# A change to a kernel

A Trainium2 kernel in Tile for eight cores. Each change is traced through the code before it is run; then its result is given, and at the end why.

## The inputs

From the reference program:

~~~python
D_MODEL = 2048
BATCH = 1
SEQ = 128
DEPTH = 1
DEC_BATCH = 1
DEC_SEQ = 512
PAST_LEN = 256
GRID_W = 64
HEAD_DIM = 128
ATTN_WIDTH = D_MODEL // 2
NA_HEADS = ATTN_WIDTH // HEAD_DIM
POOL_WIDTH = D_MODEL - ATTN_WIDTH
POOL_GROUPS = 4
POOL_GROUP_WIDTH = POOL_WIDTH // POOL_GROUPS
POOL_WINDOWS = (2, 4, 8, 16)
MIX_WIDTH = ATTN_WIDTH + POOL_WIDTH
IN_WIDTH = 3 * ATTN_WIDTH + POOL_WIDTH
WIN_R_MAX = 8
WIN_C = 16
STRIP_C = 2 * WIN_C
Q_BLOCK = 128
D_FF = ((8 * D_MODEL + 3 * 256 - 1) // (3 * 256)) * 256
EPS = 1e-6
NEG = -1e30
kernel_name = "hybrid_natten_poolmix_flow_step"
_drawn_inputs = setup_float32
def setup_float32(seed: int = 0) -> dict:
    key = jax.random.key(0)
    ks = jax.random.split(key, 24)
    f32 = jnp.float32
    def nrm(k, shape, scale):
        return jax.random.normal(k, shape, f32) * scale
    def gain(k, shape):
        return 1.0 + 0.05 * jax.random.normal(k, shape, f32)
    return {
        "x_prompt": nrm(ks[0], (BATCH, SEQ, D_MODEL), 1.0),
        "x_sample": nrm(ks[1], (DEC_BATCH, DEC_SEQ, D_MODEL), 1.0),
        "cache_k": nrm(ks[2], (DEC_BATCH, DEPTH, PAST_LEN, NA_HEADS, HEAD_DIM), 1.0),
        "cache_v": nrm(ks[3], (DEC_BATCH, DEPTH, PAST_LEN, NA_HEADS, HEAD_DIM), 1.0),
        "c": nrm(ks[4], (DEC_BATCH, D_MODEL), 1.0),
        "c_ctx": nrm(ks[5], (D_MODEL,), 1.0),
        "w_ada": nrm(ks[6], (DEPTH, D_MODEL, 6 * D_MODEL), 0.5 * D_MODEL ** -0.5),
        "b_ada": nrm(ks[7], (DEPTH, 6 * D_MODEL), 0.02),
        "norm1_g": gain(ks[8], (DEPTH, D_MODEL)),
        "w_in": nrm(ks[9], (DEPTH, D_MODEL, IN_WIDTH), D_MODEL ** -0.5),
        "q_norm_g": gain(ks[10], (DEPTH, HEAD_DIM)),
        "k_norm_g": gain(ks[11], (DEPTH, HEAD_DIM)),
        "rpb": nrm(ks[12], (DEPTH, NA_HEADS, 2 * WIN_R_MAX - 1, 2 * WIN_C - 1), 0.1),
        "w_pool": nrm(ks[13], (DEPTH, POOL_GROUPS, POOL_GROUP_WIDTH, POOL_GROUP_WIDTH), POOL_GROUP_WIDTH ** -0.5),
        "pool_scale": gain(ks[14], (DEPTH, POOL_WIDTH)),
        "out_norm_attn_g": gain(ks[15], (DEPTH, ATTN_WIDTH)),
        "out_norm_pool_g": gain(ks[16], (DEPTH, POOL_WIDTH)),
        "w_out": nrm(ks[17], (DEPTH, MIX_WIDTH, D_MODEL), MIX_WIDTH ** -0.5),
        "norm2_g": gain(ks[18], (DEPTH, D_MODEL)),
        "w_gate": nrm(ks[19], (DEPTH, D_MODEL, D_FF), D_MODEL ** -0.5),
        "w_up": nrm(ks[20], (DEPTH, D_MODEL, D_FF), D_MODEL ** -0.5),
        "w_down": nrm(ks[21], (DEPTH, D_FF, D_MODEL), D_FF ** -0.5),
    }
def setup_float32(seed=0):
    import zlib
    import numpy as np
    out = dict(_drawn_inputs(seed))
    spreads = {}
    factors = {'q_norm_g': 7.568,
     'rpb': 7.637,
     'pool_scale': 5.6,
     'out_norm_attn_g': 5.533,
     'out_norm_pool_g': 5.673,
     'norm2_g': 4.224}
    for name, (base, spread) in spreads.items():
        noise = np.random.default_rng([zlib.crc32(name.encode()), seed]).standard_normal(out[name].shape)
        drawn = base * np.exp(spread * noise) if base else spread * noise
        out[name] = __import__('jax').numpy.asarray(drawn.astype(out[name].dtype))
    for name, factor in factors.items():
        out[name] = (out[name] * factor).astype(out[name].dtype)
    return out
def setup_inputs():
    return {k: jnp.asarray(v).astype(jnp.bfloat16) for k, v in setup_float32(0).items()}
~~~

## The kernel

This version passes the check below. Parts that the changes do not touch are left out, as marked.

~~~python
import numpy as np
import ml_dtypes
import concourse.bass as bass
import concourse.tile as tile
from concourse import mybir
BF = mybir.dt.bfloat16
F32 = mybir.dt.float32
AF = mybir.ActivationFunctionType
OP = mybir.AluOpType
AX = mybir.AxisListType
GROUPS = [list(range(8))]
EIGHT = ("core_a", "core_b", "hbm")
K = 1024
# ... lines 14 to 16 left out
P3 = 90 * K
# ... lines 18 to 20 left out
CHUNKS = ([4, 0, 1], [2, 3])
# ... lines 22 to 56 left out
        rows.append(np.concatenate([s[0], s[1], s[2], s[3], p], axis=1))
# ... lines 58 to 70 left out
def kernel(tc: tile.TileContext, ins: dict, outs: list) -> None:
    nc = tc.nc
    V, S, G, PE, SP = nc.vector, nc.scalar, nc.gpsimd, nc.tensor, nc.sync
# ... lines 74 to 85 left out
    with (
        tc.sbuf_pool(name="arena", bufs=1) as ar,
        tc.sbuf_pool(name="keep", bufs=1) as kp,
        tc.psum_pool(name="psum", bufs=1) as pp,
    ):
        def at(off, shape, dt, name, bufs=1):
            return ar.tile(shape, dt, name=name, tag=name, offset=off, bufs=bufs)
        def small(shape, dt, name, bufs=1):
            return kp.tile(shape, dt, name=name, tag=name, bufs=bufs)
        def ps_big():
            return pp.tile([128, 1024], F32, name="ps_s", tag="s", bufs=2)
        def ps_po():
            return pp.tile([128, 512], F32, name="ps_po", tag="po", bufs=1)
        def ps_fill():
            return pp.tile([128, 512], F32, name="ps_fill", tag="fill", bufs=2)
        def ps_tp(shape=(128, 1024), dt=BF):
            return pp.tile(list(shape), dt, name="ps_tp", tag="tp", bufs=1)
        def gather(dst, src, stream):
            dst, src = dst.bitcast(F32), src.bitcast(F32)
            with tc.collective(replica_groups=GROUPS, shared_outs=[dst], sems=1, stream=stream) as cc:
                inc = cc.remote_dma_broadcast_einops(
# ... lines 107 to 112 stand in the diff
        S.dma_start(vecA[16:32, :], ins["c_ctx"][:].rearrange("(k p) -> k p", p=128))
        cst = small([128, 800], BF, "cst")
        G.dma_start(cst[:], consts[:])
        ident = cst[:, 0:128]
        jrev = cst[:, 128:256]
        mk = cst[0:16, 256:544]
        identf = cst[:, 544:800].bitcast(F32)
        G.dma_start(vecA[32:48, :], ins["norm1_g"][:].rearrange("o (k p) -> (o k) p", p=128))
        pid = nc.partition_id()
        x80 = at(P4, [80, 2048], BF, "x80")
        SP.dma_start(x80[0:64, :], ins["x_sample"][0][bass.ds(pid * 64, 64), :])
        SP.dma_start(x80[64:80, :], ins["x_prompt"][0][bass.ds(pid * 16, 16), :])
# ... lines 125 to 133 left out
        mhalf = small([128, 4], F32, "mhalf")
        V.memset(mhalf[:], -0.5)
        onesf = small([128, 128], F32, "onesf")
# ... lines 137 to 145 stand in the diff
            if j not in ada:
                ada[j] = at(P3, [128, 16, 256], BF, "ada", bufs=4)
            for h in (0, 1) if half is None else (half,):
                it = SP.dma_start(
                    ada[j][:, h * 8:h * 8 + 8, :], wada[:, h * 8:h * 8 + 8, bass.ds(pid * 256 + j * 2048, 256)])
            return it
# ... lines 152 to 155 left out
        vecB = small([12, 128], BF, "vecB")
        vecC = small([7, 128], BF, "vecC")
        G.dma_start(
            vecB[0:12, :],
            ins["b_ada"][:].rearrange("o (j r t p) -> (o j) r t p", j=6, r=8, t=2)[:, bass.ds(pid, 1), :, :],
        )
        G.dma_start(vecC[0:2, :], ins["norm2_g"][:].rearrange("o (t p) -> (o t) p", p=128))
        for i, n in enumerate(["out_norm_attn_g", "pool_scale", "out_norm_pool_g", "q_norm_g", "k_norm_g"]):
            G.dma_start(vecC[2 + i:3 + i, :], ins[n][:])
        winu = ins["w_in"][:].rearrange("o (k p) n -> (o p) k n", p=128)
        w_qkv = at(P2, [128, 16, 384], BF, "w_qkv")
        w_u = at(P2 + 12 * K, [128, 16, 256], BF, "w_u")
        winq = ins["w_in"][:].rearrange("o (k p) (j n) -> (o p) k j n", p=128, j=4)
        def load_qkv(a, b):
            for j in range(3):
                SP.dma_start(w_qkv[:, a:b, j * 128:(j + 1) * 128],
                             winq[:, a:b, j, bass.ds(pid * 128, 128)])
        def gate(ap, src, eng=None):
            s3 = src.unsqueeze(2).to_broadcast(list(ap.shape)) if len(ap.shape) == 3 else src
            (V if eng is None else eng).tensor_copy(ap, s3)
# ... lines 176 to 182 stand in the diff
        V.tensor_scalar(ce[:], cT[:, 0:32], -80.0, None, OP.max)
        S.activation(ce[:], ce[:], AF.Exp, scale=-1.0)
        V.tensor_scalar(ce[:], ce[:], 1.0, None, OP.add)
# ... lines 186 to 193 left out
        xn = at(P4 + 4 * K, [80, 2048], BF, "xn")
        r1 = small([80, 1], F32, "r1")
        S.activation(xn[:], x80[:], AF.Square, scale=2048.0 ** -0.5, accum_out=r1[:])
        rsqrt(r1[:])
        V.tensor_scalar(xn[:], x80[:], r1[:, 0:1], None, OP.mult)
        payA = at(P4 + 10 * K + 768, [128, 16, 48], BF, "payA")
        payB = at(P4 + 9 * K + 512, [128, 514], BF, "payB")
        payBv = payB[:, 0:512].rearrange("p (k f) -> p k f", f=32)
        for half in range(2):
# ... lines 203 to 209 stand in the diff
            S.activation(payA[:, ks, 32:48], tv[:, :, 64:80], AF.Copy)
            V.tensor_copy(payBv[:, ks, :], tv[:, :, 32:64])
        hA = at(P4 + 12 * K + 512, [128, 8, 768], BF, "hA")
        hB = at(P4, [128, 8, 514], BF, "hB")
# ... lines 214 to 221 stand in the diff
        adaS = small([128, 6, 2, 2], F32, "adaS")
        def ada_mm(*js, ps=None, prior=None, pe_prior=None):
            ps = ps_fill() if ps is None else ps
# ... lines 225 to 231 stand in the diff
            a, n = min(js), len(js)
            it = V.tensor_tensor(
# ... lines 234 to 236 left out
            if prior is not None:
                after(it, prior)
        ada_mm(1, 0)
        ev1 = small([128, 8, 8], F32, "ev1")
        gather(ev1[:], adaS[:, 0:2, :, :].rearrange("p j t c -> p (j t c)"), "e1")
        wt = small([128, 128], BF, "junk", bufs=2)
# ... lines 243 to 251 stand in the diff
        psop = small([128, 1], F32, "psop")
        psr = small([128, 1], F32, "psr")
# ... lines 254 to 261 left out
        gate(w_qkv[0:1, 2:16, 0:384:128], adaS[0:1, 0, 0, 0:1])
        for (a, b) in ((2, 4), (4, 8), (8, 12), (12, 16)):
# ... lines 264 to 270 stand in the diff
            if eng is V:
                last["V"] = V.tensor_scalar(dst, src, scl, sft, OP.mult, OP.add)
            else:
                last["S"] = S.activation(dst, src, AF.Identity, scale=scl, bias=sft)
# ... lines 275 to 277 left out
        def hview(t, k):
            return hM[:, k, t * 128:(t + 1) * 128]
        qT = at(P5 + 20 * K, [128, 5, 128], BF, "qT")
        kT = at(P5 + 20 * K + 1280, [128, 5, 128], BF, "kT")
        vt = at(P5 + 20 * K + 2560, [128, 5, 128], BF, "vt")
        PG = [(4,), (0, 1), (2, 3)]
        pay_p = [small([128, 130 * len(g)], BF, "pay_p%d" % i) for i, g in enumerate(PG)]
        pay_kv = small([128, 258], BF, "pay_kv")
        def qkv_post(t, ps):
            junk = small([128, 128], BF, "junk", bufs=2)
            st = small([128, 2], F32, "st", bufs=2)
            i0 = S.activation(junk[:], ps[:, 0:128], AF.Square, scale=128.0 ** -0.5, accum_out=st[:, 0:1])
            after(i0, last["S"])
            S.activation(junk[:], ps[:, 128:256], AF.Square, scale=128.0 ** -0.5, accum_out=st[:, 1:2])
            rsqrt(st[:])
            qk = at(P5 + 24 * K, [128, 256], BF, "qk", bufs=2)
            i1 = V.tensor_tensor(qk[:].rearrange("p (j f) -> p j f", j=2),
                                 ps[:, 0:256].rearrange("p (j f) -> p j f", j=2),
                                 st[:].unsqueeze(2).to_broadcast([128, 2, 128]), OP.mult)
# ... lines 297 to 304 stand in the diff
                V.tensor_tensor(pay_kv[:, 0:128], qk[:, 128:256], kgb[:], OP.mult)
                V.tensor_copy(pay_kv[:, 128:256], vt[:, 4, :])
        pqs = ps_big()
        pq = {4: pqs[:, 0:512], 0: pqs[:, 512:1024], 1: ps_po()}
        for k in range(16):
            modulate(hM[:, k, 512:640].rearrange("p (r c) -> p r c", c=16), hA4[:, :, k, 32:48], k, 1, S)
            modulate_pair(hA4, k, 0, V)
            if k == 14:
# ... lines 313 to 319 stand in the diff
        kgb = small([128, 128], BF, "kgb")
        kg_ap = ins["k_norm_g"][:]
        gate(w_u[0:1, 0:16:8, 0:1], hM[0:1, 15, 0:1])
        for h in range(2):
            SP.dma_start(
# ... lines 325 to 327 left out
        gate(kgb[0:1, 0:1], hM[0:1, 15, 0:1])
        SP.dma_start(kgb[:], bass.AP(kg_ap.tensor, 0, [[0, 128], [1, 128]]))
        ck = at(P5 + 28 * K, [128, 2, 128], BF, "ck")
        gate(ck[0:1, 0, 0:1], hM[0:1, 15, 0:1])
        SP.dma_start(ck[:], ins["cache_k"][:].rearrange("a b (t p) h d -> (a b p) t (h d)", p=128))
        wp = small([128, 2, 128], BF, "wp")
        gate(wp[0:1, 0, 0:1], hM[0:1, 15, 0:1])
        SP.dma_start(wp[:], ins["w_pool"][:].rearrange("a b (t p) e -> (a b p) t e", p=128))
        cv = at(P5 + 28 * K + 512, [128, 2, 128], BF, "cv")
        gate(cv[0:1, 0, 0:1], hM[0:1, 15, 0:1])
# ... lines 338 to 340 left out
        band = at(P5 + 8 * K, [128, 2176], BF, "band")
# ... lines 342 to 344 left out
        wg = at(0, [128, 16, 704], BF, "wg")
# ... lines 346 to 353 left out
        def load_late():
            row_store(0, 2)
            order = [last["row"]]
            for t in (4, 0, 1):
                if t == 4:
                    order.append(SP.dma_start(xs[:, t, :], ins["x_prompt"][0][:, bass.ds(pid * 256, 256)]))
                else:
                    order.append(load_xs(t))
            order.append(row_load(0))
            for a, b in zip(order, order[1:]):
                after(b, a)
        def load_xs(t):
            return SP.dma_start(xs[:, t, :], xs_view[:, t * 16:(t + 1) * 16, bass.ds(pid * 256, 256)])
        pqB = ps_big()
        pq2 = {2: pqB[:, 0:512], 3: pqB[:, 512:1024]}
        for t in (4, 0, 1):
            qkv_post(t, pq[t])
        wuT = at(P4, [128, 2, 2048], BF, "wuT")
        w_c = at(P4 + 10 * K + 512, [128, 16, 128], BF, "w_c")
        def wu_T(g, k0):
# ... lines 374 to 380 stand in the diff
            src = tp[:].rearrange("p (c f) -> p c f", c=2)
            if g % 2 == 0:
                V.tensor_copy(wuT[:, :, 512 * g:512 * g + 512], src)
            else:
                S.activation(wuT[:, :, 512 * g:512 * g + 512], src, AF.Copy)
            return it
        def make_wc(g):
            ps = ps_fill()
# ... lines 389 to 395 stand in the diff
                S.activation(dst, ps[:], AF.Copy)
            else:
# ... lines 398 to 404 stand in the diff
            if k in (7, 9, 12, 14):
                last["T", k + 1] = wu_T((7, 9, 12, 14).index(k), k)
# ... lines 407 to 413 stand in the diff
        wu = at(22 * K, [128, 16, 704], BF, "wu")
        usrc = ins["w_up"][:].rearrange("o (k p) n -> (o p) k n", p=128)
        def load_gu(a, b, src=None, which=(0, 1)):
            for (w, d) in [((wg, gsrc), (wu, usrc))[i] for i in which]:
                if src is not None:
                    gate(w[0:1, 0, a:a + src.shape[-1]], src)
                SP.dma_start(w[:, :, a:b], d[:, :, a:b])
        rowg = small([128, 2, 2, 256], F32, "rowg")
        def row_store(gi, j):
            for c in range(2):
                last["row"] = SP.dma_start(row_d[gi][c:c + 1, :].rearrange("o (t p) -> (o p) t", p=128), adaS[:, j, :, c])
        def row_load(gi):
            return SP.dma_start(rowg[:, gi, :, :].rearrange("p c f -> p (c f)"),
# ... lines 427 to 434 left out
        def attention(t):
            for _ in attention_steps(t):
                pass
        def attention_steps(t, order=()):
            order = dict(order)
            def step(n, inst):
                if n in order:
                    after(inst, last[order[n]])
# ... lines 443 to 469 stand in the diff
            nm = small([128, 2], F32, "nm", bufs=2)
            it = V.tensor_reduce(nm[:, 0:1], ps[:, 0:n], AX.X, OP.max, negate=True)
            if t in (2, 3):
                after(it, last["vseq"])
            p = at(P5 + 15 * K, [128, 640], BF, "p", bufs=2)
            S.activation(p[:, 0:n], ps[:, 0:n], AF.Exp, bias=nm[:, 0:1], accum_out=nm[:, 1:2])
            yield
            it = V.reciprocal(nm[:, 1:2], nm[:, 1:2])
            if t in (2, 3):
                after(it, last["vseq"])
            V.tensor_scalar(p[:, 0:n], p[:, 0:n], nm[:, 1:2], None, OP.mult)
# ... lines 481 to 487 stand in the diff
            V.tensor_copy(pT[:, 0:n], tp[:, 0:n])
            yield
            po = ps_po()
            for i in range(nt):
                if i * 128 < nloc:
# ... lines 493 to 499 stand in the diff
            ch = 0 if t in CHUNKS[0] else 1
            i = CHUNKS[ch].index(t)
            pay = pay_a1 if ch else pay_a[t]
            po_ = i * 128 if ch else 0
            S.activation(pay[:, po_:po_ + 128], po[:, 0:128], AF.Copy, scale=vb[:, 14:15])
            sq = small([128, 128], BF, "sq", bufs=2)
# ... lines 506 to 512 stand in the diff
        evp = [at(P4, [128, 8, 130], BF, "evp0"), at(P4 + 2080, [128, 8, 260], BF, "evp1"),
               at(P4 + 6240, [128, 8, 260], BF, "evp2")]
        y0 = at(P5 + 12 * K + 512, [128, 5, 128], BF, "y0")
# ... lines 516 to 522 stand in the diff
        NEIGH = {0: (0, 1, 3), 1: (0, 1, 2), 2: (1, 3, 2), 3: (0, 3, 2)}
        sqp = at(P5 + 25 * K, [128, 640], BF, "sqp")
        def pool(g):
            toks = PG[g]
            n = len(toks) * 128
            ps = ps_fill() if g else ps_big()
# ... lines 529 to 538 stand in the diff
            S.activation(sqp[:, o:o + n], ps[:, 0:n], AF.Square, scale=psr[:, 0:1])
            V.tensor_scalar(pay[:, 0:n], ps[:, 0:n], psop[:, 0:1], None, OP.mult)
            yield
            if g == 0:
                pst, c0 = ps, 512
            else:
                if g == 1:
# ... lines 546 to 552 stand in the diff
            yield
        attention(4)
# ... lines 555 to 566 left out
        next(pl[0])
        y_tile(1)
        next(pl[0])
        y_tile(3)
        y_tile(2)
        next(pl[1])
        next(pl[2])
        next(pl[1])
        next(pl[2])
# ... lines 576 to 582 stand in the diff
        def vseq(inst):
            if "vseq" in last:
                after(inst, last["vseq"])
            last["vseq"] = inst
        def rms(ev, name, late=False):
            n = ev.shape[1]
            rr = small([128, 3], F32, name, bufs=3)
            vseq(V.tensor_reduce(rr[:, 0:n], ev, AX.X, OP.add))
            rsqrt(rr[:, 0:n], late=late)
            return rr
        def rank_sums(ev):
# ... lines 594 to 602 stand in the diff
                                        OP.mult, OP.mult))
            vseq(V.tensor_tensor(x1[:, t, :], ta[:], xs[:, t, :], OP.add))
        def pool_tile(ch, i, rP):
            return pool_tile_b(ch, i, *pool_tile_a(ch, i, rP))
        def pool_tile_a(ch, i, rP):
# ... lines 608 to 616 stand in the diff
            x1b = small([128, 256], BF, "x1b", bufs=2)
            vseq(V.tensor_tensor(x1b[:], tb[:], x1[:, t, :], OP.add))
            return tb, x1b
        def pool_tile_b(ch, i, tb, x1b):
            t = CHUNKS[ch][i]
# ... lines 622 to 628 stand in the diff
            S.activation(pay3[t][:, 0:128], tp[:, 0:128], AF.Copy, scale=s2[:, 0, cnd:cnd + 1])
            S.activation(pay3[t][:, 129:257], tp[:, 128:256], AF.Copy, scale=s2[:, 1, cnd:cnd + 1])
            gather(ev3[ch][:, i], pay3[t][:], "e3%d" % t)
            return t, tb
# ... lines 633 to 641 stand in the diff
        SP.dma_start(wg[:, 8:16, 0:256], gsrc[:, 8:16, 0:256])
# ... lines 643 to 648 stand in the diff
        attn_tile(0, 0, rA4[:, 0:1])
        tile4 = pool_tile_a(0, 0, rP4[:, 0:1])
        rA0 = rms_att0(1, 3)
        ada_mm(4, 3, prior=last["vseq"], pe_prior=last["pm", 4])
# ... lines 653 to 655 left out
        for t in (1, 2, 3):
            V.memset(pay3[t][:, 128:258:129], 0.0)
        for t, cnd in ((4, 1), (0, 0)):
# ... lines 659 to 688 stand in the diff
            rA1 = rms(rank_sums(eva[1][:, :, 256:260]), "rA", late=True)
# ... lines 690 to 696 stand in the diff
            SP.dma_start(outs[2][0, 0].rearrange("t h d -> t (h d)"), ev_kv[:, :, 0:128])
            SP.dma_start(outs[3][0, 0].rearrange("t h d -> t (h d)"), ev_kv[:, :, 128:256])
            dsrc = ins["w_down"][:].rearrange("o (r f) n -> (o r) f n", r=8)
            gate(wd[0:1, :, 0:6:5, 0:1].rearrange("p r t n -> p r (t n)"), pay3[3][0:1, 258:260].bitcast(F32))
            for r in range(8):
                SP.dma_start(wd[:, r, 0:5, :], dsrc[r, 0:640, :].rearrange("(t p) n -> p t n", p=128))
# ... lines 703 to 708 stand in the diff
            [at(P4, [128, 8, 3, 256], BF, "arB0"), at(P4 + 12 * K + 256, [128, 8, 3, 256], BF, "arB1")],
        ]
# ... lines 711 to 716 stand in the diff
            W = nt * w1
            r2 = small([128, 3], F32, "r2", bufs=2)
            red = V.tensor_reduce(
                r2[:, 0:nt], ev3[ch][:, :, :, 258:260].bitcast(F32).rearrange("p i r o -> p i (r o)"),
                AX.X, OP.add)
            if ch == 1:
                tc.add_manual_dep(red.ins, mark.ins.name, mybir.DependencyInfo(
                    mybir.DependencyClass.NoSync, mybir.DependencyReason.DATA), reason="engine order")
            rsqrt(r2[:, 0:nt], late=ch == 1)
            rb = None
# ... lines 727 to 733 stand in the diff
                            wh = at(44 * K, [128, 16, 128], BF, "wh")
# ... lines 735 to 741 stand in the diff
                        gp, up = ps[0:64, 0:512], ps[64:128, 0:512]
# ... lines 743 to 759 stand in the diff
                    if ch == 0:
                        V.tensor_copy(bgu[0:m, ft, 0, :], gp[:, 128:258:129])
                        V.tensor_copy(bgu[0:m, ft, 1, :], up[:, 128:258:129])
                    g1 = at(P3 + 24 * K, [128, 384], F32, "g1", bufs=2)
                    u1 = at(P3 + 27 * K, [128, 384], F32, "u1", bufs=2)
                    sg = at(P3 + 30 * K, [128, 384], BF, "sg", bufs=2)
                    for (d1, src, rr) in ((g1, gp, rb[0:m, 0:n]), (u1, up, rbu[:, 0:n])):
# ... lines 767 to 769 left out
                    spans = ((0, 128, 0), (128, 384, 1)) if ch == 0 else ((0, 256, 1),)
                    for (a, b, cnd) in spans:
                        sa = S.activation(sg[0:m, a:b], g1[0:m, a:b], AF.Silu, bias=bgu[0:m, ft, 0, cnd:cnd + 1])
                        stt = V.scalar_tensor_tensor(
                            aw[ch][0:m, ft, a:b],
                            u1[0:m, a:b], bgu[0:m, ft, 1, cnd:cnd + 1], sg[0:m, a:b], OP.add, OP.mult)
                    if ch == 0 and ft == 0:
                        ada[5] = at(P3, [128, 16, 256], BF, "ada", bufs=4)
# ... lines 778 to 784 stand in the diff
                        mark = stt
                        ada_mm(5)
                        row_store(1, 5)
                        row_load(1)
                    if ch == 0 and ft == 2:
                        mark0 = (stt, sa)
                dst = arv[ch][grp]
                gather(dst[:].rearrange("p r t f -> p r (t f)"),
                       aw[ch][:, 3 * grp:3 * grp + 3, :].rearrange("p t f -> p (t f)"), "e4%d%d" % (ch, grp))
        nt_last = len(CHUNKS[1]) - 1
        ys_view = outs[1][0].rearrange("(r c) d -> r c d", c=64)
        for ch, toks in enumerate(CHUNKS):
            for i, t in enumerate(toks):
                cnd = 1 if t == 4 else 0
                final = ch == 1 and i == nt_last
                halves = ((0, 128), (128, 256)) if final else ((0, 256),)
                if not final:
                    fo = small([128, 256], BF, "fo", bufs=2)
                fin = at((ch * 3 + i) * 4 * K, [128, 8, 256], BF, "fin%d" % t)
# ... lines 804 to 807 left out
                for hi, (a, b) in enumerate(halves):
                    pd = ps_po() if (i + hi) % 2 == 0 else ps_fill()
                    pd2 = ps_big()
                    w = b - a
# ... lines 812 to 818 stand in the diff
                    tz = small([128, 256], F32, "ta", bufs=2)
                    V.tensor_tensor(tz[:, a:b], pd2[:, 0:w], rowg[:, 1, cnd, a:b], OP.mult)
# ... lines 821 to 827 stand in the diff
                    if final:
                        foh, finh = small([128, 256], BF, "fo", bufs=2)[:, 0:128], fin[:, :, a:b]
                    else:
                        foh, finh = fo[:], fin[:]
                    V.tensor_tensor(foh, ty[:, a:b], x1[:, t, a:b], OP.add)
                    gather(finh, foh, "e5%d%d" % (t, hi))
                SP.dma_start(dst3, fin[:])
~~~

## The check

Each version is built for the chip and then run in the instruction-level simulator with its race detector on. The run must end, and the outputs must be finite and agree with the reference within bounds. A version can fail by a data race, a semaphore race, a deadlock, NaN or inf, wrong values, a read of memory that it has not written, or a refusal by the build. The simulator fills memory that was never written with NaN and refuses most reads of bytes that still belong to an earlier tile. Tile gives a tile its slot at its first write; tiles of one tag take their slots in the order in which the code first writes them, while other ready work may be reordered; a deadlock over slots is found when the kernel is built.

## Change 1, to the kernel above

~~~diff
--- before.py
+++ after.py
@@ -107,6 +107,19 @@
                     dst, src, remote_sem=cc.sems[0], repeat="R p f -> S p R f")
                 cc.wait_inc(cc.sems[0], inc, acquire=[dst])
                 return cc.last_trigger
+        last = {}
+        def after(inst, prior):
+            tc.add_manual_dep(inst.ins, prior.ins.name, mybir.DependencyInfo(
+                mybir.DependencyClass.NoSync, mybir.DependencyReason.DATA), reason="engine order")
+        def chain(it):
+            if last.get("chain"):
+                after(it, last["pe"])
+            last["pe"] = it
+            return it
+        def mm(*a, **kw):
+            return chain(PE.matmul(*a, **kw))
+        def tr(*a):
+            return chain(PE.transpose(*a))
         S.preload_act_table_set("natural_log_exp_and_others")
         vecA = small([48, 128], BF, "vecA")
         S.dma_start(vecA[0:16, :], ins["c"][:].rearrange("o (k p) -> (o k) p", p=128))
@@ -137,9 +150,6 @@
         V.memset(onesf[:], 1.0)
         ones1 = small([128, 1], BF, "ones1")
         V.memset(ones1[:], 1.0)
-        def after(inst, prior):
-            tc.add_manual_dep(inst.ins, prior.ins.name, mybir.DependencyInfo(
-                mybir.DependencyClass.NoSync, mybir.DependencyReason.DATA), reason="engine order")
         wada = ins["w_ada"][:].rearrange("o (k p) n -> (o p) k n", p=128)
         ada = {}
         def load_ada(j, half=None):
@@ -176,7 +186,7 @@
         load_qkv(0, 2)
         SP.dma_start(rp[:, 16:16 + 465], ins["rpb"][:].rearrange("o h a b -> (o h) (a b)"))
         ptA = ps_tp((128, 48))
-        PE.transpose(ptA[:, 0:32], vecA[0:32, :], cst[0:32, 0:32])
+        tr(ptA[:, 0:32], vecA[0:32, :], cst[0:32, 0:32])
         cT = small([128, 48], F32, "cT")
         V.tensor_copy(cT[:, 0:32], ptA[:, 0:32])
         ce = small([128, 32], F32, "ce")
@@ -203,7 +213,7 @@
             tp = ps_tp() if half == 0 else pp.tile([128, 1024], BF, name="ps_fb", tag="fill", bufs=2)
             for kk in range(8):
                 k = half * 8 + kk
-                PE.transpose(tp[:, kk * 80:(kk + 1) * 80], xn[:, k * 128:(k + 1) * 128], cst[0:80, 0:80])
+                tr(tp[:, kk * 80:(kk + 1) * 80], xn[:, k * 128:(k + 1) * 128], cst[0:80, 0:80])
             tv = tp[:, 0:640].rearrange("p (k f) -> p k f", f=80)
             ks = slice(half * 8, half * 8 + 8)
             V.tensor_copy(payA[:, ks, 0:32], tv[:, :, 0:32])
@@ -214,8 +224,8 @@
         hM = at(PH, [128, 16, 640], BF, "hM")
         gather(hA[:], payA[:].rearrange("p k f -> p (k f)"), "xA")
         ptB = ps_tp((128, 64))
-        PE.transpose(ptB[:, 0:12], vecB[:], cst[0:12, 0:12])
-        PE.transpose(ptB[:, 16:64], vecA[:], cst[0:48, 0:48])
+        tr(ptB[:, 0:12], vecB[:], cst[0:12, 0:12])
+        tr(ptB[:, 16:64], vecA[:], cst[0:48, 0:48])
         vb = small([128, 19], F32, "vb")
         V.tensor_copy(vb[:, 0:12], ptB[:, 0:12])
         V.tensor_copy(cT[:, 32:48], ptB[:, 48:64])
@@ -225,7 +235,7 @@
             for j in js:
                 for t in range(2):
                     for k in range(16):
-                        it = PE.matmul(ps[:, 4 * j + 2 * t:4 * j + 2 * t + 2], lhsT=ada[j][:, k, t * 128:(t + 1) * 128],
+                        it = mm(ps[:, 4 * j + 2 * t:4 * j + 2 * t + 2], lhsT=ada[j][:, k, t * 128:(t + 1) * 128],
                                        rhs=sc[:, k, :], start=k == 0, stop=k == 15)
                         if pe_prior is not None:
                             after(it, pe_prior)
@@ -243,9 +253,9 @@
         V.tensor_scalar(wt[:], ident, adaS[:, 0, 0, 0:1], None, OP.mult)
         warm = ps_po()
         for i in range(6):
-            PE.matmul(warm[:], lhsT=wt[:], rhs=cst[:, 0:512], start=True, stop=True)
+            mm(warm[:], lhsT=wt[:], rhs=cst[:, 0:512], start=True, stop=True)
         ptC = ps_tp((128, 8))
-        PE.transpose(ptC[:, 0:7], vecC[:], cst[0:7, 0:7])
+        tr(ptC[:, 0:7], vecC[:], cst[0:7, 0:7])
         V.tensor_copy(vb[:, 12:19], ptC[:, 0:7])
         qs = small([128, 1], F32, "qs")
         V.scalar_tensor_tensor(qs[:], vb[:, 17:18], 128.0 ** -0.5, vb[:, 18:19], OP.mult, OP.mult)
@@ -264,7 +274,6 @@
             load_qkv(a, b)
         hA4 = hA[:].rearrange("p r (k f) -> p r k f", f=48)
         hB4 = hB[:, :, 0:512].rearrange("p r (k f) -> p r k f", f=32)
-        last = {}
         def modulate(dst, src, k, cnd, eng):
             scl = s1[:, cnd, k:k + 1]
             sft = ev1[:, k // 2, (k % 2) * 2 + cnd:(k % 2) * 2 + cnd + 1]
@@ -297,8 +306,8 @@
             after(i1, last["V"])
             S.activation(vt[:, t, :], ps[:, 256:384], AF.Copy)
             tp = ps_tp()
-            PE.transpose(tp[:, 0:128], qk[:, 0:128], ident)
-            PE.transpose(tp[:, 128:256], qk[:, 128:256], ident)
+            tr(tp[:, 0:128], qk[:, 0:128], ident)
+            tr(tp[:, 128:256], qk[:, 128:256], ident)
             V.tensor_copy(qT[:, t, :], tp[:, 0:128])
             V.tensor_scalar(kT[:, t, :], tp[:, 128:256], qs[:, 0:1], None, OP.mult)
             if t == 4:
@@ -313,7 +322,7 @@
                 V.tensor_copy(payB[:, 512:514], hM[:, 14, 0:2])
                 gather(hB[:], payB[:], "xB")
             for t in (4, 0, 1):
-                PE.matmul(pq[t][:, 0:384], lhsT=hview(t, k), rhs=w_qkv[:, k, :], start=k == 0, stop=k == 15)
+                mm(pq[t][:, 0:384], lhsT=hview(t, k), rhs=w_qkv[:, k, :], start=k == 0, stop=k == 15)
         for k in range(16):
             modulate_pair(hB4, k, 2, V if k % 3 < 2 else S)
         chunk = at(P5 + 27 * K, [128, 265], BF, "chunk")
@@ -374,7 +383,7 @@
             tp = pp.tile([128, 1024], BF, name="ps_fb", tag="fill", bufs=2)
             for c in range(2):
                 for kk in range(4):
-                    it = PE.transpose(tp[:, (c * 4 + kk) * 128:(c * 4 + kk + 1) * 128],
+                    it = tr(tp[:, (c * 4 + kk) * 128:(c * 4 + kk + 1) * 128],
                                       w_u[:, 4 * g + kk, c * 128:(c + 1) * 128], ident)
                     if c == 0 and kk == 0:
                         after(it, last["PE", k0])
@@ -389,7 +398,7 @@
             for kk in range(4):
                 k = 4 * g + kk
                 for c in range(2):
-                    PE.matmul(ps[:, kk * 128:(kk + 1) * 128], lhsT=wuT[:, c, k * 128:(k + 1) * 128],
+                    mm(ps[:, kk * 128:(kk + 1) * 128], lhsT=wuT[:, c, k * 128:(k + 1) * 128],
                               rhs=wp[:, c, :], start=c == 0, stop=c == 1)
             dst = w_c[:, 4 * g:4 * g + 4, :].rearrange("p k f -> p (k f)")
             if g % 2 == 0:
@@ -398,7 +407,7 @@
                 V.tensor_copy(dst, ps[:])
         for k in range(16):
             for t in (2, 3):
-                it = PE.matmul(pq2[t][:, 0:384], lhsT=hview(t, k), rhs=w_qkv[:, k, :], start=k == 0, stop=k == 15)
+                it = mm(pq2[t][:, 0:384], lhsT=hview(t, k), rhs=w_qkv[:, k, :], start=k == 0, stop=k == 15)
                 if ("T", k) in last and t == 2:
                     after(it, last["T", k])
                 last["PE", k] = it
@@ -407,7 +416,7 @@
         ckT = at(P5 + 29 * K, [128, 256], BF, "ckT")
         tpc = ps_tp()
         for i in range(2):
-            PE.transpose(tpc[:, i * 128:(i + 1) * 128], ck[:, i, :], ident)
+            tr(tpc[:, i * 128:(i + 1) * 128], ck[:, i, :], ident)
         V.tensor_scalar(ckT[:], tpc[:, 0:256], vb[:, 17:18], 128.0 ** -0.5, OP.mult, OP.mult)
         for t in (2, 3):
             qkv_post(t, pq2[t])
@@ -443,27 +452,27 @@
             ps = ps_big()
             if t == 4:
                 nloc, n = 128, 128
-                PE.matmul(ps[:, 0:128], lhsT=qT[:, 4, :], rhs=kT[:, 4, :], start=True, stop=True)
+                mm(ps[:, 0:128], lhsT=qT[:, 4, :], rhs=kT[:, 4, :], start=True, stop=True)
             else:
                 kts = KEYT[t]
                 nk = len(kts)
                 nloc = nk * 128
                 n = nloc + 256
-                first = PE.matmul(ps[:, 0:nloc], lhsT=qT[:, t, :],
+                first = mm(ps[:, 0:nloc], lhsT=qT[:, t, :],
                                   rhs=kT[:, kts[0]:kts[0] + nk, :], start=True, stop=False)
                 step(0, first)
                 b0 = 16 + (kts[0] - t) * 16
                 c3 = chunk[:]
                 bias_ap = bass.AP(c3.tensor, c3.offset + b0, [list(c3.ap[0]), [16, nk], [31, 8], [1, 16]])
-                PE.matmul(ps[:, 0:nloc], lhsT=jrev, rhs=bias_ap, start=False, stop=False)
+                mm(ps[:, 0:nloc], lhsT=jrev, rhs=bias_ap, start=False, stop=False)
                 m3 = mk
                 mask_ap = bass.AP(m3.tensor, m3.offset + moff[t], [list(m3.ap[0]), [16, nk], [0, 8], [1, 16]])
-                PE.matmul(ps[:, 0:nloc], lhsT=mk[:, 0:128], rhs=mask_ap, start=False, stop=True)
+                mm(ps[:, 0:nloc], lhsT=mk[:, 0:128], rhs=mask_ap, start=False, stop=True)
                 if nk == 2:
-                    PE.matmul(ps[:, nloc:nloc + 256], lhsT=qT[:, t, :], rhs=ckT[:], start=True, stop=True)
+                    mm(ps[:, nloc:nloc + 256], lhsT=qT[:, t, :], rhs=ckT[:], start=True, stop=True)
                 else:
                     for i in range(2):
-                        PE.matmul(ps[:, nloc + i * 128:nloc + (i + 1) * 128], lhsT=qT[:, t, :],
+                        mm(ps[:, nloc + i * 128:nloc + (i + 1) * 128], lhsT=qT[:, t, :],
                                   rhs=ckT[:, i * 128:(i + 1) * 128], start=True, stop=True)
             if t in (2, 3):
                 yield
@@ -481,7 +490,7 @@
             tp = ps_tp()
             nt = n // 128
             for i in range(nt):
-                it = PE.transpose(tp[:, i * 128:(i + 1) * 128], p[:, i * 128:(i + 1) * 128], ident)
+                it = tr(tp[:, i * 128:(i + 1) * 128], p[:, i * 128:(i + 1) * 128], ident)
                 if i == 0:
                     step(1, it)
             pT = at(P5 + 17 * K + 512, [128, 640], BF, "pT", bufs=2)
@@ -493,7 +502,7 @@
                     vv = vt[:, 4 if t == 4 else KEYT[t][i], :]
                 else:
                     vv = cv[:, i - nloc // 128, :]
-                it = PE.matmul(po[:, 0:128], lhsT=vv, rhs=pT[:, i * 128:(i + 1) * 128],
+                it = mm(po[:, 0:128], lhsT=vv, rhs=pT[:, i * 128:(i + 1) * 128],
                                start=i == 0, stop=i == nt - 1)
                 if i == 0:
                     step(2, it)
@@ -506,7 +515,7 @@
             S.activation(sq[:], po[:, 0:128], AF.Square, scale=1.0 / 32)
             yield
             pst = po[:, 256:512]
-            step(3, PE.matmul(pst[:, 0:1], lhsT=sq[:], rhs=ones1[:], start=True, stop=True))
+            step(3, mm(pst[:, 0:1], lhsT=sq[:], rhs=ones1[:], start=True, stop=True))
             so = 256 + 2 * i if ch else 128
             V.tensor_copy(pay[:, so:so + 2].bitcast(F32), pst[:, 0:1])
         eva = [at(P4 + 14 * K + 512, [128, 3, 8, 130], BF, "eva0"), at(P4 + 20 * K + 768, [128, 8, 260], BF, "eva1")]
@@ -516,7 +525,7 @@
         def y_tile(t):
             ps = ps_fill()
             for k in range(16):
-                last["y"] = PE.matmul(ps[:, 0:128], lhsT=hview(t, k), rhs=w_c[:, k, :], start=k == 0, stop=k == 15)
+                last["y"] = mm(ps[:, 0:128], lhsT=hview(t, k), rhs=w_c[:, k, :], start=k == 0, stop=k == 15)
             S.activation(y0[:, t, :], ps[:, 0:128], AF.Copy)
         def send_att(t):
             gather(eva[0][:, CHUNKS[0].index(t)], pay_a[t][:], "e2a%d" % t)
@@ -529,10 +538,10 @@
             for i, t in enumerate(toks):
                 dst = ps[:, i * 128:(i + 1) * 128]
                 if t == 4:
-                    PE.matmul(dst, lhsT=y0[:, 4, :], rhs=band[:, 2048:2176], start=True, stop=True)
+                    mm(dst, lhsT=y0[:, 4, :], rhs=band[:, 2048:2176], start=True, stop=True)
                 else:
                     for j, s in enumerate(NEIGH[t]):
-                        last["pool"] = PE.matmul(dst, lhsT=y0[:, s, :], rhs=band[:, s * 512 + t * 128:s * 512 + (t + 1) * 128],
+                        last["pool"] = mm(dst, lhsT=y0[:, s, :], rhs=band[:, s * 512 + t * 128:s * 512 + (t + 1) * 128],
                                   start=j == 0, stop=j == 2)
             pay = pay_p[g]
             o = (0, 128, 384)[g]
@@ -546,7 +555,7 @@
                     last["pst"] = ps_po()
                 pst, c0 = last["pst"], 2 * g
             for i in range(len(toks)):
-                PE.matmul(pst[:, c0 + i:c0 + 1 + i], lhsT=sqp[:, o + i * 128:o + (i + 1) * 128], rhs=ones1[:],
+                mm(pst[:, c0 + i:c0 + 1 + i], lhsT=sqp[:, o + i * 128:o + (i + 1) * 128], rhs=ones1[:],
                           start=True, stop=True)
             V.tensor_copy(pay[:, n:n + 2 * len(toks)].bitcast(F32), pst[:, c0:c0 + len(toks)])
             gather(evp[g][:], pay[:], "e2p%d" % g)
@@ -576,7 +585,7 @@
         def warm_pe(lhsT, n):
             w = ps_fill()
             for i in range(n):
-                PE.matmul(w[:], lhsT=lhsT, rhs=cst[:, 0:512], start=True, stop=True)
+                mm(w[:], lhsT=lhsT, rhs=cst[:, 0:512], start=True, stop=True)
         x1 = small([128, 5, 256], F32, "x1")
         pay3 = {t: small([128, 260], BF, "pay3_%d" % t) for t in (4, 0, 1, 2, 3)}
         ev3 = [at(P2, [128, 3, 8, 260], BF, "ev3a"), at(P2 + 12 * K + 512, [128, 2, 8, 260], BF, "ev3b")]
@@ -594,9 +603,9 @@
             return ev.bitcast(F32).rearrange("p r t -> p t r")
         def attn_tile(ch, i, rA):
             t = CHUNKS[ch][i]
-            ps = ps_fill()
+            ps = ps_big() if t == 4 else ps_fill()
             for r in range(8):
-                last["am", t] = PE.matmul(ps[:, 0:256], lhsT=eva[0][:, i, r, 0:128] if ch == 0 else eva[1][:, r, i * 128:(i + 1) * 128],
+                last["am", t] = mm(ps[:, 0:256], lhsT=eva[0][:, i, r, 0:128] if ch == 0 else eva[1][:, r, i * 128:(i + 1) * 128],
                                           rhs=w_out[:, r, :], start=r == 0, stop=r == 7)
             ta = small([128, 256], F32, "ta", bufs=2)
             vseq(V.scalar_tensor_tensor(ta[:], ps[:, 0:256], rA, rowg[:, 0, int(t == 4), :],
@@ -608,9 +617,9 @@
             t = CHUNKS[ch][i]
             cnd = int(t == 4)
             g, j = {4: (0, 0), 0: (1, 0), 1: (1, 1), 2: (2, 0), 3: (2, 1)}[t]
-            ps = ps_big() if t in (4, 0) else ps_fill()
+            ps = ps_big() if t == 0 else ps_fill()
             for r in range(8):
-                last["pm", t] = PE.matmul(ps[:, 0:256], lhsT=evp[g][:, r, j * 128:(j + 1) * 128],
+                last["pm", t] = mm(ps[:, 0:256], lhsT=evp[g][:, r, j * 128:(j + 1) * 128],
                                           rhs=w_out[:, 8 + r, :], start=r == 0, stop=r == 7)
             tb = at(P4 + 10 * K + 512, [128, 256], F32, "tb", bufs=3)
             vseq(V.scalar_tensor_tensor(tb[:], ps[:, 0:256], rP, rowg[:, 0, cnd, :], OP.mult, OP.mult))
@@ -622,7 +631,7 @@
             cnd = int(t == 4)
             tp = ps_tp()
             for dt_ in range(2):
-                PE.transpose(tp[:, dt_ * 128:(dt_ + 1) * 128], x1b[:, dt_ * 128:(dt_ + 1) * 128], ident)
+                tr(tp[:, dt_ * 128:(dt_ + 1) * 128], x1b[:, dt_ * 128:(dt_ + 1) * 128], ident)
             junk2 = small([128, 256], BF, "junk2", bufs=2)
             S.activation(junk2[:], x1b[:], AF.Square, scale=2048.0 ** -0.5,
                          accum_out=pay3[t][:, 258:260].bitcast(F32))
@@ -633,9 +642,7 @@
         def add_pool(pairs):
             for t, tb in pairs:
                 after(V.tensor_tensor(x1[:, t, :], tb[:], x1[:, t, :], OP.add), last["vseq"])
-        att2, att3 = (
-            attention_steps(2, {0: "pool", 1: ("am", 1), 2: ("g", 4, 0), 3: ("g", 4, 1)}),
-            attention_steps(3, {0: ("pm", 1), 1: ("g", 0, 0), 2: ("g", 0, 1), 3: ("g", 1, 1)}))
+        att2, att3 = attention_steps(2), attention_steps(3)
         def rms_att0(a, b):
             return rms(eva[0][:, a:b, :, 128:130].bitcast(F32).rearrange("p t r o -> p t (r o)"), "rA")
         gate(wg[0:1, 8, 0:1], pay_p[2][0:1, 258:259])
@@ -643,6 +650,7 @@
         gate(xs[0:1, 2:4, 0:1], pay_p[2][0:1, 258:260])
         load_xs(2)
         load_xs(3)
+        last["chain"] = True
         next(att2)
         rA4 = rms_att0(0, 1)
         rP4 = rms(rank_sums(evp[0][:, :, 128:130]), "rP")
@@ -659,30 +667,39 @@
             V.tensor_copy(pay3[t][:, 128:258:129], adaS[:, 3, :, cnd])
         done = [pool_tile_b(0, 0, *tile4)]
         attn_tile(0, 1, rA0[:, 0:1])
+        gate(wu[0:1, 0, 0:1], x1[0:1, 0, 0:1])
+        SP.dma_start(wu[:, 0:8, 0:256], usrc[:, 0:8, 0:256])
         rP0 = rms(rank_sums(evp[1][:, :, 256:260]), "rP")
-        next(att2)
-        done.append(pool_tile(0, 1, rP0[:, 0:1]))
+        tile0 = pool_tile_a(0, 1, rP0[:, 0:1])
         attn_tile(0, 2, rA0[:, 1:2])
+        done.append(pool_tile_b(0, 1, *tile0))
         tile1 = pool_tile_a(0, 2, rP0[:, 1:2])
+        next(att3)
+        ps01 = [ps_fill(), ps_fill()]
+        def gate_mm(i, ft):
+            for k in range(16):
+                mm(ps01[ft][:, i * 129:(i + 1) * 129], lhsT=wg[:, k, ft * 128:(ft + 1) * 128],
+                   rhs=ev3[0][:, i, k // 2, (k % 2) * 129:(k % 2) * 129 + 129],
+                   start=k == 0, stop=k == 15)
+        gate_mm(0, 0)
         done.append(pool_tile_b(0, 2, *tile1))
         next(att2)
+        gate(wu[0:1, 8, 0:2], pay3[1][0:1, 255:257])
+        SP.dma_start(wu[:, 8:16, 0:256], usrc[:, 8:16, 0:256])
+        load_gu(256, 704, pay3[1][0:1, 255:257])
+        gate_mm(0, 1)
+        next(att2)
+        add_pool(done)
+        gate_mm(1, 0)
+        next(att2)
         next(att3)
+        gate_mm(1, 1)
         next(att3)
-        load_gu(0, 256, pay3[1][0:1, 255:257], which=(1,))
-        load_gu(256, 704, pay3[1][0:1, 255:257])
-        add_pool(done)
-        ps01 = [ps_big(), ps_big()]
-        for i, t in enumerate(CHUNKS[0]):
-            for ft in range(2):
-                for k in range(16):
-                    last["g", t, ft] = PE.matmul(
-                        ps01[ft][:, i * 129:(i + 1) * 129], lhsT=wg[:, k, ft * 128:(ft + 1) * 128],
-                        rhs=ev3[0][:, i, k // 2, (k % 2) * 129:(k % 2) * 129 + 129],
-                        start=k == 0, stop=k == 15)
-                for a, n in {(4, 0): ((att2, 1),), (4, 1): ((att2, 1),), (0, 0): ((att3, 1),),
-                             (0, 1): ((att3, 1),), (1, 1): ((att3, 1),)}.get((t, ft), ()):
-                    for _ in range(n):
-                        next(a, None)
+        next(att2, None)
+        gate_mm(2, 0)
+        next(att3)
+        gate_mm(2, 1)
+        next(att3, None)
         gather(eva[1][:], pay_a1[:], "e2b")
         wd = at(P3, [128, 8, 6, 256], BF, "wd")
         def second_chunk():
@@ -690,7 +707,10 @@
             rP1 = rms(rank_sums(evp[2][:, :, 256:260]), "rP", late=True)
             for i in range(2):
                 attn_tile(1, i, rA1[:, i:i + 1])
-            add_pool([pool_tile(1, i, rP1[:, i:i + 1]) for i in range(2)])
+            yield
+            parts = [pool_tile_a(1, i, rP1[:, i:i + 1]) for i in range(2)]
+            yield
+            add_pool([pool_tile_b(1, i, *parts[i]) for i in range(2)])
             ev_kv = at(P4 + 20 * K, [128, 8, 258], BF, "ev_kv")
             V.tensor_copy(pay_kv[:, 256:258], pay3[3][:, 0:2])
             gather(ev_kv[:], pay_kv[:], "ekv")
@@ -703,6 +723,8 @@
             for h in range(2):
                 SP.dma_start(wd[64 * h:64 * h + 64, h:8:2, 5, :],
                              dsrc[h:8:2, 640:704, :].rearrange("r p n -> p r n"))
+            yield
+        second = second_chunk()
         aw = [at(P5 + 19 * K, [128, 6, 384], BF, "awA"), at(P5 + 24 * K, [128, 6, 256], BF, "awB")]
         arv = [
             [at(PH, [128, 8, 3, 384], BF, "arA0"), at(P5, [128, 8, 3, 384], BF, "arA1")],
@@ -711,6 +733,7 @@
         bgu = small([128, 6, 2, 2], F32, "bgu")
         FT = ([0, 1, 2], [3, 4, 5])
         for ch, toks in enumerate(CHUNKS):
+            last["chain"] = ch == 0
             nt = len(toks)
             n = nt * 128
             w1 = 129 if ch == 0 else 128
@@ -727,7 +750,7 @@
             for grp in range(2):
                 for slot, ft in enumerate(FT[grp]):
                     early = ch == 0 and ft < 2
-                    ps = ps01[ft] if early else ps_big()
+                    ps = ps_big()
                     m = 64 if ft == 5 else 128
                     if ft == 5:
                         if ch == 0:
@@ -735,7 +758,7 @@
                             after(V.tensor_copy(wh[:, :, 0:64], wg[:, :, 640:704]), mark0[0])
                             after(S.activation(wh[:, :, 64:128], wu[:, :, 640:704], AF.Copy), mark0[1])
                         for k in range(16):
-                            last["gu", 5] = PE.matmul(
+                            last["gu", 5] = mm(
                                       ps[:, 0:W], lhsT=wh[:, k, :],
                                       rhs=ev3[ch][:, :, k // 2, (k % 2) * 129:(k % 2) * 129 + w1],
                                       start=k == 0, stop=k == 15)
@@ -743,17 +766,19 @@
                     else:
                         for (wt, o2) in ((wg, 0), (wu, 512))[int(early):]:
                             for k in range(16):
-                                last["gu", ft] = PE.matmul(
+                                last["gu", ft] = mm(
                                     ps[:, o2:o2 + W], lhsT=wt[:, k, ft * 128:(ft + 1) * 128],
                                     rhs=ev3[ch][:, :, k // 2, (k % 2) * 129:(k % 2) * 129 + w1],
                                     start=k == 0, stop=k == 15)
-                        gp, up = ps[:, 0:512], ps[:, 512:1024]
+                            if ch == 0 and o2 == 0 and ft in (2, 3):
+                                next(second)
+                        gp, up = (ps01[ft] if early else ps)[:, 0:512], ps[:, 512:1024]
                     if rb is None:
-                        pr = ps_fill()
+                        pr = ps_po()
                         for i in range(nt):
                             dg = small([128, 128], F32, "dg", bufs=3)
                             V.tensor_scalar(dg[:], identf[:], r2[:, i:i + 1], None, OP.mult)
-                            PE.matmul(pr[:, i * 128:(i + 1) * 128], lhsT=onesf[:], rhs=dg[:], start=True, stop=True)
+                            mm(pr[:, i * 128:(i + 1) * 128], lhsT=onesf[:], rhs=dg[:], start=True, stop=True)
                         rb = at(P5 + 27 * K, [128, 384], F32, "rb", bufs=2)
                         S.activation(rb[:, 0:n], pr[:, 0:n], AF.Copy)
                     rbu = rb[64:128, :] if ft == 5 else rb
@@ -778,7 +803,7 @@
                         gate(ada[5][0:1, 0:16:8, 0], aw[0][0:1, 0, 382:384])
                         load_ada(5)
                     if ch == 0 and ft == 2:
-                        second_chunk()
+                        next(second)
                     if ft == 5:
                         V.tensor_copy(aw[ch][64:128, 5, 0:n], aw[ch][0:64, 5, 0:n])
                     if ch == 0 and ft == 4:
@@ -812,7 +837,7 @@
                     tok = slice(i * 128, (i + 1) * 128)
                     for r in range(8):
                         h = r % 2
-                        it = PE.matmul((pd, pd2)[h][:, 0:w], lhsT=arv[ch][1][64 * h:64 * h + 64, r, 2, tok],
+                        it = mm((pd, pd2)[h][:, 0:w], lhsT=arv[ch][1][64 * h:64 * h + 64, r, 2, tok],
                                        rhs=wd[64 * h:64 * h + 64, r, 5, a:b], start=r < 2, stop=h == 1 and r == 7)
                         if ch == 0 and r == 0:
                             after(it, last["gu", 5])
@@ -821,7 +846,7 @@
                     V.tensor_tensor(x1[:, t, a:b], x1[:, t, a:b], tz[:, a:b], OP.add)
                     for ft in range(5):
                         for r in range(8):
-                            PE.matmul(pd[:, 0:w], lhsT=arv[ch][ft // 3][:, r, ft % 3, tok],
+                            mm(pd[:, 0:w], lhsT=arv[ch][ft // 3][:, r, ft % 3, tok],
                                       rhs=wd[:, r, ft, a:b], start=False, stop=ft == 4 and r == 7)
                     ty = small([128, 256], F32, "ta", bufs=2)
                     V.tensor_tensor(ty[:, a:b], pd[:, 0:b - a], rowg[:, 1, cnd, a:b], OP.mult)
~~~

### Trace

1. The diff in order.
   - `last`, `after`, `chain`, `mm` and `tr` are defined early; the later `after` and `last = {}` go.
   - Every PE call becomes `mm` or `tr`. The chain is active only while `last["chain"]` is true.
   - `attn_tile` takes `ps_big` for t=4; `pool_tile_a` takes `ps_big` only for t=0.
   - The `order` maps of `att2` and `att3` go.
   - The first-chunk schedule is rewritten. `ps01` becomes two `ps_fill` tiles, and the wu loads for columns 0:256 are split.
   - `second_chunk` becomes a generator with three yields, resumed at ft 2 and ft 3.
   - `pr` moves to `ps_po`; early `gp` comes from `ps01[ft]` and `up` from a fresh `ps_big`.

2. Names. `chain` reads `last["pe"]` only when `last.get("chain")` is true. The flag is set just before the first `next(att2)`, after many transposes have set `last["pe"]`. `last["g", ...]` is no longer written; its printed readers were the removed `order` maps. `last["pm", 4]` is still written before `ada_mm(4, 3, ...)`. Closed.

3. Generator counts. For t=2 and 3, `attention_steps` has four yields: after scores, after exp, after the pT copy and after sq. That makes five segments.
   - `att2`: 0 at the top, 1 after `pool_tile_b(0, 2)`, 2 after `gate_mm(0, 1)`, 3 after `gate_mm(1, 0)`, 4 by `next(att2, None)`.
   - `att3`: 0 before `ps01`, 1 after att2's segment 3, 2 after `gate_mm(1, 1)`, 3 after `gate_mm(2, 0)`, 4 at the end.
   
   Both finish before `gather(eva[1][:], pay_a1[:], "e2b")`. `second` is resumed at ft 2 after the gate half, at ft 2's end, and at ft 3 after the gate half: three resumes meet three yields, with no StopIteration.

4. Is a PE instruction chained ahead of the release it needs? Tag "s" has two slots. att2's scores (A) stay until segment 1. attn t=4 (B) is read in `attn_tile`. pool t=0 (C) takes B's slot after the `ta` operation. att3's scores (D) take C's slot after the `tb` operation. A is still live throughout, so this works if a free slot is taken, and would cycle if C had to inherit A's slot: A's reduce is ordered after `last["vseq"]`, which follows C's read. The builder is described as allocating from the free pool, so C finds B's slot. A is freed in segment 1 and D in att3's segment 1, both before the ft 0 `ps_big`. Closed on that description; this is the place with least margin.

5. Tag "fill", two slots: pool t=4, ada(4,3), attn 0, attn 1 and pool t=1 each get their reader before the next two claims. Then `ps01[0]` is first written at `gate_mm(0, 0)` and `ps01[1]` at `gate_mm(0, 1)`, and both are held to ft 0 and ft 1. Does anything claim fill between? Attention uses s, tp and po; `pool_tile_b` uses tp; `pr` is now po. The next claim is `attn_tile(1, 0)` in `second`, inside ft 2, after both ft 0 and ft 1 readers. With `pr` left on fill there would have been a cycle; it was moved. Closed.

6. Tags "po" and "tp", one slot each. att2 writes po in segment 3 and its last reader is in segment 4. att3's po is in its segment 3, one step after `next(att2, None)`. `pr` follows att3's segment 4, and ch 1's `pr` precedes the first `pd`. Every tp tile is read in the segment that writes it. Closed.

7. SBUF rotation. `tb` has three buffers: tiles 4, 0 and 1 are live until `add_pool(done)`, exactly three; the second chunk needs two. `x1b` has two: in the first chunk each a part is followed by its b part before the next a part; in the second, two a parts precede two b parts, exactly two. `p`, `pT`, `nm` and `sq` have two each for att2 and att3. Closed.

8. PSUM accumulation. `ps01[ft]` receives columns 0:129, 129:258 and 258:387, within 512. Each 16-matmul group runs from start to stop, and the chain puts no second group for that bank inside it. The Trainium skill's PSUM page says the first matmul clears bits over the bank, not data, so finished groups keep their values. The `up` half uses 512:899 of a separate tile; its unwritten lower half is never read when `early`, since `gp` comes from `ps01`. Closed.

9. Operands. `gate_mm(i, ft)` reads `wg` columns 0:256 and `ev3[0][:, i]`. Tile i's gather is issued by `pool_tile_b` before it: i=0 and i=1 before `gate_mm(0, 0)`, i=2 immediately after it and before `gate_mm(2, 0)`. The first rows of wg's load stand in left-out lines, unchanged. wu columns 0:256 get rows 0:8, gated on `x1[0:1, 0, 0:1]`, which `attn_tile(0, 1)` wrote, and rows 8:16, gated on `pay3[1][0:1, 255:257]`, written by the ScalarE copy into 129:257. `load_gu(256, 704, ...)` covers the rest, so all of wu is loaded before its use. Gate shapes are [1,1] and [1,2] on both sides.

10. Does loading wu earlier overwrite something live at 22K to 44K? The tiles read between the old and new points include w_out, xs, evp, eva and tb. w_out, xs and tb's tag are used again by the second chunk, when wu is already live in the old order. evp and eva sit at P4 offsets, as evp2 and eva1, also read then. Tile tracks the remaining overlaps. P4's value is left out, so this rests on that coexistence.

11. Second chunk's split. The x1b and tb values precede the in-place `add_pool`. `ev_kv` at P4+20K overlaps eva1, whose readers are in the first segment. wd's first write moves later, to ft 3, still before its down-projection reads. The e40 gather for group 0 now precedes e32 and e33, identically on every core, and needs neither. `rms(..., late=True)` depends on left-out code with unchanged arguments.

12. Chain against manual edges: PE edges follow code order, vseq edges follow code order, and att reduces point at earlier vseq entries. The chain is off from ch 1 onward, so down-projection may reorder as before. `add_manual_dep` with `NoSync` adds only scheduling order, so no semaphore wait is lost.

13. The riskiest access is pool t=0's `ps_big` written while att2's scores stay live; B's read in `attn_tile(0, 0)` frees the slot it uses. No fault survives the trace, so the forecast is a pass, with a slot deadlock as the remaining risk.

Verdict before the run: it passes the check (chance of passing: 80 in 100).

### Result

The version deadlocked.

~~~text
concourse.bass_interp.DeadlockException: Deadlock detected!
Tile g1_1396 (needed by I-1399, InstTensorTensor from kernel.py::792) is waiting for a slot of tag 'g1' (without tag= or offset=, a tile's tag is its name) of pool 'arena' (bufs=2); live tiles on the bytes of that tag's free slots: ada_1373.
Tile u1_1397 (needed by I-1400, InstTensorTensor from kernel.py::792) is waiting for a slot of tag 'u1' (without tag= or offset=, a tile's tag is its name) of pool 'arena' (bufs=2); live tiles on the bytes of that tag's free slots: ada_1373.
Tile fin4_1969 (needed by I-2027, InstRemoteDMABroadcastHostgenTriggerAnt from kernel.py::105) is waiting for a slot of tag 'fin4' (without tag= or offset=, a tile's tag is its name) of pool 'arena' (bufs=1); live tiles on the bytes of that tag's free slots: wg_453.
Tile ps_s_1512 (needed by I-1513, InstMatmult from kernel.py::120) is waiting for a slot of tag 's' of pool 'psum' (bufs=2); all of that tag's slots are held by ps_s_1377, ps_s_1405.
Tile arB1_1327 (needed by I-1964, InstRemoteDMABroadcastHostgenTriggerAnt from kernel.py::105) is waiting for a slot of tag 'arB1' (without tag= or offset=, a tile's tag is its name) of pool 'arena' (bufs=1); live tiles on the bytes of that tag's free slots: ev_kv_1555.
If the tiles on a line above must be live at the same time, raise bufs= for their tag or give some of them another tag.
If tiles on the same bytes must be live at the same time, give one of them other bytes, for example with offset= or a larger ring window.
Core 0, ins I-1401, InstActivation from kernel.py::797 deadlocked waiting for instruction I-1399, InstTensorTensor from kernel.py::792 to complete in instruction I-1401
Core 0, ins I-1402, InstTensorScalarPtr from kernel.py::798 deadlocked waiting for instruction I-1400, InstTensorTensor from kernel.py::792 to complete in instruction I-1402
[cut]
~~~

## Trying a fix

The message says that the second g1 and u1 pair, of ft 1, lacks bytes because `ada_1373` is live on them. That is `ada[5]`, written after ft 0; four 8 KiB slots from P3 cover g1 and u1 at P3+24K and P3+27K. Its last readers are the matmuls of `ada_mm(5)`, traced in ft 4. The tag-s line closes the cycle: `ps_s_1377` (ft 1) and `ps_s_1405` (ft 2) hold both slots, so ft 3's `ps_s_1512` waits for ft 1's reads, which need g1 and u1. The line that set it off is `after(it, last["pe"])` in `chain`: formerly those matmuls could run ahead of ft 3. The fin4 and arB1 lines follow; the message is cut. A repair must put `ada_mm(5)` before ft 3's matmuls; moving the call keeps the chain whole.

~~~diff
--- before.py
+++ after.py
@@ -805,9 +805,9 @@
                     if ch == 0 and ft == 2:
                         next(second)
+                        ada_mm(5)
                     if ft == 5:
                         V.tensor_copy(aw[ch][64:128, 5, 0:n], aw[ch][0:64, 5, 0:n])
                     if ch == 0 and ft == 4:
                         mark = stt
-                        ada_mm(5)
                         row_store(1, 5)
                         row_load(1)
~~~

The chain now reaches `ada_mm(5)` before `ps_s_1512`, so `ada[5]` ends without ft 1's results and g1 and u1 get their bytes. The new need is tag fill: `ps01[1]` keeps one slot until ft 1 is read, so attention and pool tiles 2 and 3 and then `ada_mm(5)` pass through the other, each with its own reader. No fill tile is listed as waiting, which favours this. A later fault hidden behind the deadlock, in the left-out `late` path or the arena overlaps, remains the risk. Chance of passing: 79 in 100.

The patched version passed the check.

The pass confirms that placing `ada_mm(5)` ahead of ft 3's matmuls breaks the cycle; the patched version was not run on a chip. The cause's "A repair must put `ada_mm(5)` before ft 3's matmuls" is too strong: bytes for `ada[5]` clear of `g1`, `u1` and `sg` would also break this cycle. The chain stays whole, and ft 1's drain still waits for `ada_mm(5)`.

## Why change 1 failed

Of tiles placed by offset that overlap, Tile keeps the first writes in program order, and each waits for the last use of the tiles written earlier on its bytes. So work needed to reach that last use must not need the later tile. The same `ada`, `g1` and `u1` lines stand in the passing kernel. There no chain tied `ada_mm(5)` to ft 2 and ft 3; it could run once its load and a `fill` slot were ready.

On a chip. The build stops while the instructions are being ordered, so no program exists and nothing reaches a chip.

The trace in hindsight. Step 12 stopped short: "PE edges follow code order, vseq edges follow code order" is true, but the step tested the chain against manual edges only and took agreement with code order as proof. Slot releases are edges too, and SBUF slots were never set against the chain. Step 7, "SBUF rotation", stopped at `tb`, `x1b`, `p`, `pT`, `nm` and `sq`; no step visited `ada[5]`, `g1`, `u1` or `sg`.

The printed code gave the warning: the `ada` ring reaches over the bytes of `g1`, and `ada[5]` is claimed after ft 0 but was read only at ft 4. Which slot it takes cannot be read from the printed code, so the last slot had to be treated as possible. The patched version leaves the bytes shared and moves the read.

Step 4 put the least margin in the `s` slots at `pool_tile_a`; the named `s` wait is only a link of the later cycle. Step 13 repeated that choice, and its "No fault survives the trace" was false, since the trace had never looked at the bytes where this fault lay.

To carry over. When a change adds order between instructions, find each tile whose last use is now held behind other work. Then check that nothing ordered ahead of that use needs the tile's bytes, directly or through a chain of slots, whether by its own tag or by an overlapping offset. Where the slot is not known, check every slot of its ring.
